# A change to a kernel

A Trainium2 kernel in raw Bass. Each change is traced through the code before it is run; then its result is given, and at the end why.

## The inputs

From the reference program:

~~~python
D_MODEL = 1024
BATCH = 1
SEQ = 2048
DEPTH = 2
DEC_BATCH = 8
DEC_SEQ = 1
PAST_LEN = 2048
PAGE_SIZE = 128
N_A = DEPTH // 2
N_B = DEPTH - N_A
N_HEADS = 16
HEAD_DIM = 64
N_KV = 2
GROUP = N_HEADS // N_KV
D_MAIN = N_HEADS * HEAD_DIM
D_RNN = D_MAIN
N_BLOCKS = 16
BLOCK_W = D_RNN // N_BLOCKS
CONV_W = 4
LRU_C = 8.0
WINDOW = 128
ROPE_THETA = 10000.0
N_MEM = 256
MEM_HEADS = 4
MEM_HD = 128
D_MEMW = MEM_HEADS * MEM_HD
D_IN = 2 * D_MAIN + 2 * D_MEMW
D_CAT = D_MAIN + D_MEMW
EPS = 1e-6
NEG = -1e30
kernel_name = "hawk_yoco_swa_sink_memxattn_step"
_drawn_inputs = setup_inputs
def setup_inputs(seed: int = 0) -> dict:
    key = jax.random.key(seed)
    ks = jax.random.split(key, 25)
    nrm = jax.random.normal
    a0 = jax.random.uniform(ks[20], (N_A, D_RNN), minval=0.9, maxval=0.999)
    return {
        'x_prompt': nrm(ks[0], (BATCH, SEQ, D_MODEL), jnp.float32),
        'x_sample': nrm(ks[1], (DEC_BATCH, DEC_SEQ, D_MODEL), jnp.float32),
        'cache_mem_k': nrm(ks[2], (DEPTH, DEC_BATCH, N_MEM, MEM_HEADS, MEM_HD), jnp.float32),
        'cache_mem_v': nrm(ks[3], (DEPTH, DEC_BATCH, N_MEM, MEM_HEADS, MEM_HD), jnp.float32),
        'state_lru_h': 0.5 * nrm(ks[4], (N_A, DEC_BATCH, D_RNN), jnp.float32),
        'state_conv': nrm(ks[5], (N_A, DEC_BATCH, CONV_W - 1, D_RNN), jnp.float32),
        'cache_win_k': nrm(ks[6], (DEC_BATCH, WINDOW, N_KV, HEAD_DIM), jnp.float32),
        'cache_win_v': nrm(ks[7], (DEC_BATCH, WINDOW, N_KV, HEAD_DIM), jnp.float32),
        'mem_prompt': nrm(ks[8], (BATCH, N_MEM, D_MODEL), jnp.float32),
        'norm_g': 1.0 + 0.05 * nrm(ks[9], (DEPTH, D_MODEL), jnp.float32),
        'w_in': nrm(ks[10], (DEPTH, D_MODEL, D_IN), jnp.float32) * D_MODEL ** -0.5,
        'w_out': nrm(ks[11], (DEPTH, D_CAT, D_MODEL), jnp.float32) * D_CAT ** -0.5,
        'mem_norm_g': 1.0 + 0.05 * nrm(ks[12], (DEPTH, D_MODEL), jnp.float32),
        'w_mem_kv': nrm(ks[13], (DEPTH, D_MODEL, 2 * D_MEMW), jnp.float32) * D_MODEL ** -0.5,
        'conv_w': nrm(ks[14], (N_A, CONV_W, D_RNN), jnp.float32) * CONV_W ** -0.5,
        'conv_b': 0.02 * nrm(ks[15], (N_A, D_RNN), jnp.float32),
        'lru_wa': nrm(ks[16], (N_A, N_BLOCKS, BLOCK_W, BLOCK_W), jnp.float32) * BLOCK_W ** -0.5,
        'lru_ba': 0.1 * nrm(ks[17], (N_A, D_RNN), jnp.float32),
        'lru_wx': nrm(ks[18], (N_A, N_BLOCKS, BLOCK_W, BLOCK_W), jnp.float32) * BLOCK_W ** -0.5,
        'lru_bx': 0.1 * nrm(ks[19], (N_A, D_RNN), jnp.float32),
        'lru_lambda': jnp.log(a0) - jnp.log1p(-a0),
        'kv_norm_g': 1.0 + 0.05 * nrm(ks[21], (D_MODEL,), jnp.float32),
        'w_kv': nrm(ks[22], (D_MODEL, 2 * N_KV * HEAD_DIM), jnp.float32) * D_MODEL ** -0.5,
        'sinks': 0.5 * nrm(ks[23], (N_B, N_HEADS), jnp.float32),
        'final_g': 1.0 + 0.05 * nrm(ks[24], (D_MODEL,), jnp.float32),
    }
def setup_inputs(seed=0):
    import zlib
    import numpy as np
    out = dict(_drawn_inputs(seed))
    spreads = {}
    factors = {}
    for name, (base, spread) in spreads.items():
        noise = np.random.default_rng([zlib.crc32(name.encode()), seed]).standard_normal(out[name].shape)
        drawn = base * np.exp(spread * noise) if base else spread * noise
        out[name] = __import__('jax').numpy.asarray(drawn.astype(out[name].dtype))
    for name, factor in factors.items():
        out[name] = (out[name] * factor).astype(out[name].dtype)
    return out
~~~

## The kernel

This version passes the check below. Parts that the changes do not touch are left out, as marked.

~~~python
import numpy as np
import concourse.bass as bass
from concourse import mybir
from contextlib import ExitStack
F32 = mybir.dt.float32
F32R = mybir.dt.float32r
ALU = mybir.AluOpType
ACT = mybir.ActivationFunctionType
AX_X = mybir.AxisListType.X
D = 1024
KT = D // 128
T = 2048
# ... lines 13 to 16 left out
NCH = T // CH
# ... lines 18 to 21 left out
NMH = 4
# ... lines 23 to 40 left out
class Mem:
    def __init__(self, nc, ctx):
# ... lines 43 to 96 left out
        self.kmt_d = nc.dram_tensor("kmt_scratch", (128, NMH * M), F32).ap()
# ... lines 98 to 106 left out
def start(nc, m, sem, A, outs):
# ... lines 108 to 128 left out
    kmt, vm = m.at("kmt0", [128, NMH, M], V0 + 40992), m.at("vm0", [128, 2, DMEM], V0 + 45088)
# ... lines 130 to 425 left out
def items(nc, m, sem, l, A, st, prior=None):
    P = f"it{l}_"
    names = ("w_hi w_lo b_done g_done b_free g_free kv_ld s_done m_ready e_done p_ready t_done pta_ready "
             "ptv_ready o_done z_ready gz_free n_done n_free zeros").split()
    names += ("ach uc_ready ri_done q2_ready sq_ready a_ready" if l == 0 else
              "cs_ld q_ready d_ready es_done x_cur kc_ld k_ready v_tr v_ready wk_t wk_r wk_out").split()
    B = {n: 0 for n in names}
    if l == 0:
        S = {n: sem(P + n) for n in names}
        loaded, row_stored = ([sem(f"{P}{n}{p}") for p in range(2)] for n in ("w_loaded", "row_stored"))
        stored = [sem(f"{P}stored{p}") for p in range(4)]
    else:
        S = {n: prior["S"][n] if n in prior["S"] else st[n] if n in st else sem(P + n) for n in names}
        loaded, row_stored, stored = prior["loaded"], prior["row_stored"], prior["stored"]
        B.update({n: NCH * NI for n in ("b_done", "g_done", "b_free", "g_free", "z_ready", "gz_free")},
                 **{n: NI for n in ("n_done", "n_free")}, w_hi=KT * NI, w_lo=KT * NI,
                 **{n: NCH * NMH for n in ("s_done", "m_ready", "p_ready", "t_done", "pta_ready", "ptv_ready", "o_done")},
                 e_done=4 * NCH * NMH, zeros=1, **st["ended"])
# ... lines 444 to 446 left out
    after = lambda n, count: (S[n], B[n] + count)
# ... lines 448 to 462 left out
    else:
# ... lines 464 to 466 left out
        kmt, vm = buf("kmt", [128, NMH, M], 41984), buf("vm", [128, 2, DMEM], 46080)
# ... lines 468 to 474 left out
    row_bank = {"kv": S3, "mem": S3, "main": S3 if l == 0 else T1}
    NP = (NI - NMH) // 2
    NW = NI + l
    first = {"kv": 0, "mem": l, "main": l + NMH}
    G = NMH * NCH
    def item(kind, i, p):
        return 2 * i + p + first[kind]
    def proj(kind, i, p, c):
        return NCH * item(kind, i, p) + c
    def chunk(kind, i, p, c):
        return NCH * (item(kind, i, p) - l) + c
    def before(i, p, c, n=1):
# ... lines 487 to 498 left out
    halves = (range(0, KT // 2), range(KT // 2, KT))
    def weights_act(act, w, ks=range(KT)):
        act.wait_ge(loaded[w % 2], loaded_0 + 16 * (w // 2 + 1))
        for k in ks:
            nc.scalar.activation(m.w_hi[w % 2][:, k, :], m.w_raw[w % 2][:, k, :], ACT.Copy,
                                 scale=m.prm[:, k, gain(w):gain(w) + 1]).then_inc(S["w_hi"], 1)
    def weights_low(v, w, ks=range(KT)):
        if w and 0 in ks:
            v.wait_ge(S["n_done"], B["n_done"] + w + 1)
        for k in ks:
            v.wait_ge(S["w_hi"], B["w_hi"] + KT * w + k + 1)
            nc.vector.scalar_tensor_tensor(m.w_lo[w % 2][:, k, :], m.w_raw[w % 2][:, k, :], m.prm[:, k, gain(w):gain(w) + 1],
                                           m.w_hi[w % 2][:, k, :].bitcast(F32), ALU.mult, ALU.subtract).then_inc(S["w_lo"], 1)
    def project(pe, kind, i, p, b, c, ready=None):
        ps, w = (PB, PG)[b], item(kind, i, p)
# ... lines 514 to 524 left out
    def project_samples(pe, kind, w):
        ps = row_bank[kind][:, 0:256]
        pe.wait_ge(S["n_free"], B["n_free"] + w + 1)
# ... lines 528 to 539 left out
    def evac_samples(act, kind, w):
# ... lines 541 to 544 left out
        nc.scalar.activation(row[w % 2][0:n, :], row_bank[kind][0:n, 0:256], ACT.Copy).then_inc(S["n_free"], 1)
    def store_samples(s, kind, w):
        n = 2 * NS if w == 0 else 128
        s.wait_ge(S["n_free"], B["n_free"] + w + 2)
        s.dma_start(m.srow_d[0:n, 256 * w:256 * w + 256], row[w % 2][0:n, :]).then_inc(row_stored[w % 2], 16)
    def of_samples(do, eng, kind, i, p):
        w = item(kind, i, p)
# ... lines 552 to 572 left out
    def store_z(s, kind, i, p, c):
        g = chunk(kind, i, p, c)
        s.wait_ge(S["z_ready"], B["z_ready"] + g + 1)
        s.dma_start(m.z_d[item(kind, i, p) - l, :, c * CH:(c + 1) * CH], gz[g % NG][:, :]).then_inc(stored[g % NG], 16)
# ... lines 577 to 640 left out
    def mem_act(act, between=None):
        for q, (i, p, c) in enumerate(MEM):
# ... lines 643 to 652 left out
            if c in (1, 2):
                weights_act(act, item("mem", i, p) + 1, halves[c - 1])
# ... lines 655 to 663 left out
    def mem_dve(v, chn):
        for q, (i, p, c) in enumerate(MEM):
# ... lines 666 to 671 left out
            if c in (2, 3):
                weights_low(v, item("mem", i, p) + 1, halves[c - 2])
    def mem_sp(s):
        for q, (i, p, c) in enumerate(MEM):
            if c == 0:
                w = item("mem", i, p)
# ... lines 678 to 698 left out
    def lru_pe(pe):
        for q in range(NL + 1):
            if q < NL:
                project(pe, "main", *LRU[q][:2], 0, q % 4)
# ... lines 703 to 706 left out
            if q < NL:
                project(pe, "main", *LRU[q][:2], 1, q % 4)
            if q == 0:
                mem_values(pe, *MEM[-1])
            if q < NL and q % 4 == 1:
                of_samples(project_samples, pe, "main", *LRU[q][:2])
# ... lines 713 to 727 left out
    def lru_act(act, ahead):
        chn = Chain(act, S["ach"])
        for q in range(NL + 2):
# ... lines 731 to 735 left out
            if q % 4 in (1, 2) and q < NL - 4:
                weights_act(act, item("main", *LRU[q][:2]) + 1, halves[q % 4 - 1])
            if q < NL:
                c = q % 4
                evac_branch(act, "main", *LRU[q], u_sb[:, 3 + c * CH:3 + (c + 1) * CH])
            if 1 <= q <= NL:
                lru_tanh(act, chn, q - 1)
            if q < NL:
                ahead["tiles_act"](act, q)
                evac_gate(act, "main", *LRU[q])
            ahead["weights_act"](act, q)
# ... lines 747 to 750 left out
            if q < NL and q % 4 == 1:
                of_samples(evac_samples, act, "main", *LRU[q][:2])
    def lru_conv(v, chn, q):
# ... lines 754 to 757 left out
        v.wait_ge(S["b_free"], B["b_free"] + proj("main", i, p, c) + 2)
# ... lines 759 to 770 left out
    def lru_scan(v, chn, q):
# ... lines 772 to 776 left out
        gate_result(v, "main", i, p, c, hh[c % 2][:, :])
        if c == NCH - 1:
            nc.vector.tensor_copy(m.out_t[:, 2 * i + p, 0:1], hh[c % 2][:, CH - 1:CH])
    def lru_dve(v, chn, ahead):
        for q in range(NL + 2):
# ... lines 782 to 786 left out
            if 1 <= q <= NL:
                gate_product(v, "main", *LRU[q - 1])
# ... lines 789 to 794 left out
            if q % 4 in (2, 3) and q < NL - 4:
                weights_low(v, item("main", *LRU[q][:2]) + 1, halves[q % 4 - 2])
# ... lines 797 to 802 left out
    def lru_sp(s, ahead):
        for q in range(NL + 2):
# ... lines 805 to 807 left out
            if q < NL and q % 4 == 0:
                i, p, c = LRU[q]
                w = item("main", i, p)
# ... lines 811 to 813 left out
                if q == 0:
                    s.wait_ge(S["p_ready"], B["p_ready"] + G)
                    load_bd(s, 0, 0)
                if (i, p) != (NP - 1, 1):
                    if q >= 4:
                        s.wait_ge(S["ri_done"], B["ri_done"] + q)
                    load_bd(s, i + p, 1 - p)
            if q == 0:
                store_z(s, "mem", *MEM[-2])
                store_z(s, "mem", *MEM[-1])
            if q >= 2:
                store_z(s, "main", *LRU[q - 2])
            if q < NL and q % 4 == 1:
                of_samples(store_samples, s, "main", *LRU[q][:2])
    def kv_flip(pe, c):
        pe.wait_ge(S["g_free"], B["g_free"] + c + 2)
        if c:
            pe.wait_ge(S["v_ready"], B["v_ready"] + c)
        for t in range(4):
            last = nc.tensor.transpose(T0[:, t * 128:(t + 1) * 128], vT[:, t * 128:(t + 1) * 128], m.ident[:, :])
        last.then_inc(S["v_tr"], 1)
    def kv_pe(pe, ready, free):
        for c in range(NCH):
            project(pe, "kv", 0, 0, 0, c, ready)
            free(pe, c)
            project(pe, "kv", 0, 0, 1, c)
            if c:
                kv_flip(pe, c - 1)
            if c == 1:
                of_samples(project_samples, pe, "kv", 0, 0)
    def kv_end_pe(pe):
        kv_flip(pe, NCH - 1)
        pe.wait_ge(S["k_ready"], B["k_ready"] + NCH)
        nc.tensor.transpose(T1[:, 0:128], kT[:, TT * 128:(TT + 1) * 128], m.ident[:, :]).then_inc(S["wk_t"], 1)
    def kv_act(act, behind):
        for c in range(NCH):
            if c:
                act.wait_ge(S["k_ready"], B["k_ready"] + c)
            evac_branch(act, "kv", 0, 0, c, kraw[:, :])
            act.wait_ge(S["g_done"], B["g_done"] + c + 1)
            if c:
                act.wait_ge(S["v_tr"], B["v_tr"] + c)
            nc.scalar.activation(vT[:, :], PG, ACT.Copy).then_inc(S["g_free"], 1)
            behind(act, c)
            if c:
                kv_values(act, c - 1)
            if c in (1, 2):
                weights_act(act, 1, halves[c - 1])
            if c == 1:
                of_samples(evac_samples, act, "kv", 0, 0)
    def kv_values(act, c):
        act.wait_ge(S["v_tr"], B["v_tr"] + c + 1)
        nc.scalar.activation(kV[:, 4 * c + 1:4 * c + 5, :], T0.rearrange("p (t e) -> p t e", t=4), ACT.Copy).then_inc(S["v_ready"], 1)
    def kv_end_act(act):
        kv_values(act, NCH - 1)
        act.wait_ge(S["wk_t"], B["wk_t"] + 1)
        nc.scalar.activation(wk[:, :], T1[:, 0:128], ACT.Copy).then_inc(S["wk_r"], 1)
    def kv_dve(v, chn):
        for c in range(NCH):
            v.wait_ge(S["b_free"], B["b_free"] + c + 2)
            chn.link(nc.vector.stream_shuffle(krot[:, :], kraw[:, :], PAIRS))
            v.wait_ge(S["kc_ld"], B["kc_ld"] + 16 * (c + 1))
            nc.vector.tensor_tensor(kraw[:, :], kraw[:, :], kcs[:, 0, :], ALU.mult)
            chn.link(nc.vector.tensor_tensor(krot[:, :], krot[:, :], kcs[:, 1, :], ALU.mult))
            nc.vector.tensor_tensor(kT[:, 128 + c * CH:128 + (c + 1) * CH], kraw[:, :], krot[:, :], ALU.add).then_inc(S["k_ready"], 1)
            if c in (2, 3):
                weights_low(v, 1, halves[c - 2])
    def kv_sp(s, outs):
        for c in range(NCH):
            if c:
                s.wait_ge(S["k_ready"], B["k_ready"] + c)
            s.dma_start(kcs[:, :, :], A["rope"][:, :, c * CH:(c + 1) * CH]).then_inc(S["kc_ld"], 16)
            if c == 1:
                of_samples(store_samples, s, "kv", 0, 0)
        s.wait_ge(S["wk_r"], B["wk_r"] + 1)
        s.dma_start(outs["wk_p"][0].rearrange("w g d -> w (g d)"), wk[:, :]).then_inc(S["wk_out"], 16)
        s.dma_start(outs["wv_p"][0].rearrange("w g d -> w (g d)"), kV[:, TT, :]).then_inc(S["wk_out"], 16)
    NQ = NCH * 2 * NP
    ipc = lambda q: (q // 8, q // 4 % 2, q % 4)
    def swa_flip(pe, q):
# ... lines 894 to 901 stand in the diff
        last.then_inc(S["t_done"], 1)
    def swa_scores(pe, q):
        c = q % NCH
        pe.wait_ge(S["q_ready"], B["q_ready"] + q + 1)
        if q:
            pe.wait_ge(S["m_ready"], B["m_ready"] + G + q)
        else:
            pe.wait_ge(S["z_ready"], B["z_ready"] + G)
            pe.wait_ge(S["n_free"], B["n_free"] + NMH + 3)
            pe.wait_ge(S["zeros"], B["zeros"] + 2)
            pe.wait_ge(S["k_ready"], B["k_ready"] + NCH)
            pe.wait_ge(S["v_ready"], B["v_ready"] + NCH)
        for t in range(4):
            for h in range(2):
                last = nc.tensor.matmul(m.bank[2 + 2 * h + t // 2][:, (t % 2) * 256:(t % 2 + 1) * 256],
                                        qf[q % 2][64 * h:64 * h + 64, t * 128:(t + 1) * 128],
                                        kT[64 * h:64 * h + 64, (4 * c + t) * 128:(4 * c + t + 2) * 128], start=True, stop=True)
        last.then_inc(S["s_done"], 1)
    def swa_values(pe, q):
        c = q % NCH
        pe.wait_ge(S["ptv_ready"], B["ptv_ready"] + G + q + 1)
        for t in range(4):
            for kt in range(2):
                for h in range(2):
                    last = nc.tensor.matmul(T0[64 * h:64 * h + 64, t * 128:(t + 1) * 128], kV[:, 4 * c + t + kt, 64 * h:64 * h + 64],
                                            PTs[:, h, kt, t * 128:(t + 1) * 128], start=(kt == 0), stop=(kt == 1))
        last.then_inc(S["o_done"], 1)
    def swa_pe(pe, tail):
        for q in range(NQ + 2):
            if q < NQ:
                project(pe, "main", *ipc(q)[:2], 0, q % 4)
            if q == 0:
                mem_flip(pe, *MEM[-1])
            if q >= 2:
                swa_flip(pe, q - 2)
            if 1 <= q <= NQ:
                swa_scores(pe, q - 1)
            if q < NQ:
                project(pe, "main", *ipc(q)[:2], 1, q % 4)
            else:
                tail(pe, q - NQ)
            if q == 0:
# ... lines 944 to 950 stand in the diff
        if q:
            act.wait_ge(S["t_done"], B["t_done"] + G + q)
        nc.scalar.activation(X[:, :, :], s_cur, ACT.Copy).then_inc(S["x_cur"], 1)
    def swa_exp(act, q):
        act.wait_ge(S["m_ready"], B["m_ready"] + G + q + 1)
        for j in range(8):
            e = nc.scalar.activation(X[:, j, :], X[:, j, :], ACT.Exp, bias=negm[:, j:j + 1], accum_out=rs[:, j:j + 1])
        e.then_inc(S["e_done"], 1)
        act.wait_ge(S["d_ready"], B["d_ready"] + q + 1)
        nc.scalar.activation(es, es, ACT.Exp).then_inc(S["es_done"], 1)
    def swa_act(act, ahead):
        for q in range(NQ + 2):
            if q == 0:
                mem_exp(act, *MEM[-1])
            if q < NQ:
                if q >= 1:
                    act.wait_ge(S["q_ready"], B["q_ready"] + q)
                evac_branch(act, "main", *ipc(q), qraw[:, :], SWA_SCALE)
            if 1 <= q <= NQ:
                swa_current(act, q - 1)
                ahead["weights_act"](act, q)
                swa_exp(act, q - 1)
            ahead["tiles_act"](act, q)
            if q < NQ:
                evac_gate(act, "main", *ipc(q))
# ... lines 976 to 984 stand in the diff
        if q:
            v.wait_ge(S["o_done"], B["o_done"] + G + q)
        for h in range(2):
            for a in range(2):
                r = nc.vector.tensor_tensor(PTs[:, h, a, :].rearrange("p (t k) -> p t k", t=4),
                                            (T0, T1)[h].rearrange("p (t k) -> p t k", t=4),
                                            m.tmask[:, a, :].unsqueeze(1).broadcast_to([128, 4, 128]), ALU.mult)
        r.then_inc(S["ptv_ready"], 1)
    def swa_rope(v, chn, q):
        x, y = qraw[:, :], qf[q % 2][:, :]
        v.wait_ge(S["b_free"], B["b_free"] + proj("main", *ipc(q)) + 2)
        if q >= 2:
            v.wait_ge(S["s_done"], B["s_done"] + G + q - 1)
        chn.link(nc.vector.stream_shuffle(y, x, PAIRS))
        v.wait_ge(S["cs_ld"], B["cs_ld"] + 16 * (q + 1))
        nc.vector.tensor_tensor(x, x, cs[:, 0, :], ALU.mult)
        chn.link(nc.vector.tensor_tensor(y, y, cs[:, 1, :], ALU.mult))
        nc.vector.tensor_tensor(y, x, y, ALU.add).then_inc(S["q_ready"], 1)
    def swa_max(v, chn, q):
        p, c = q // 4 % 2, q % NCH
        if c == 0:
            nc.vector.tensor_copy(sk[p][:, 0:1], m.sink_bc[:, q // 4:q // 4 + 1])
            chn.link(nc.vector.tensor_copy(sk[p][:, 1:2], m.sink_bc[:, 8 + q // 4:9 + q // 4]))
            chn.link(nc.vector.tensor_scalar(nsk[p], sk[p], -1.0, None, ALU.mult))
        v.wait_ge(S["x_cur"], B["x_cur"] + q + 1)
        pick = m.pick[:, :].bitcast(mybir.dt.int32)
        if c == 0:
            halves = X[:, :, :].rearrange("p (h t) k -> p h t k", h=2)
            prev = s_prev.rearrange("p (h t) k -> p h t k", h=2)
            for h in range(2):
                nc.vector.copy_predicated(halves[:, h, 0, :], pick, m.neg.broadcast_to([128, 128]))
                r = nc.vector.copy_predicated(halves[:, h, 1:4, :], pick.unsqueeze(1).broadcast_to([128, 3, 128]), prev[:, h, 1:4, :])
        else:
            r = nc.vector.copy_predicated(X[:, :, :], pick.unsqueeze(1).broadcast_to([128, 8, 128]), s_prev)
        chn.link(r)
        chn.link(nc.vector.tensor_reduce(mx[:, :], X[:, :, :], AX_X, ALU.max, negate=True))
        nc.vector.tensor_tensor(negm.rearrange("p (h t) -> p h t", h=2), mx.rearrange("p (h t) -> p h t", h=2), bc(nsk[p], 4), ALU.min).then_inc(S["m_ready"], 1)
        v.wait_ge(S["m_ready"], B["m_ready"] + G + q + 1)
        nc.vector.tensor_tensor(es.rearrange("p (h t) -> p h t", h=2), negm.rearrange("p (h t) -> p h t", h=2),
                                bc(sk[p], 4), ALU.add).then_inc(S["d_ready"], 1)
    def swa_norm(v, chn, q):
        v.wait_ge(S["e_done"], B["e_done"] + NCH * NMH * 4 + q + 1)
        v.wait_ge(S["es_done"], B["es_done"] + q + 1)
        chn.link(nc.vector.tensor_tensor(sden, rs[:, :], es[:, :], ALU.add))
        chn.link(nc.vector.reciprocal(rinv[:, :], sden))
        nc.vector.tensor_tensor(X[:, :, :], X[:, :, :], bc(rinv, 128), ALU.mult).then_inc(S["p_ready"], 1)
    def swa_result(v, q):
        v.wait_ge(S["o_done"], B["o_done"] + G + q + 1)
        gate_result(v, "main", *ipc(q), T0)
    def swa_dve(v, chn, ahead):
        for q in range(NQ + 2):
            if q == 0:
                mem_head(v, chn, G - 1)
            if q >= 2:
                swa_weights(v, q - 2)
            if q < NQ:
                swa_rope(v, chn, q)
            if 1 <= q <= NQ:
                swa_max(v, chn, q - 1)
            if q == 0:
                mem_result(v, *MEM[-1])
            if q >= 2:
                swa_result(v, q - 2)
            if 1 <= q <= NQ:
                swa_norm(v, chn, q - 1)
# ... lines 1050 to 1057 stand in the diff
                s.wait_ge(S["q_ready"], B["q_ready"] + q)
            else:
                s.wait_ge(S["s_done"], B["s_done"] + G)
                s.wait_ge(S["m_ready"], B["m_ready"] + G)
            s.dma_start(cs[:, :, :], A["rope"][:, :, q % 4 * CH:(q % 4 + 1) * CH]).then_inc(S["cs_ld"], 16)
        for q in range(NQ + 2):
            ahead["weights_sp"](s, q)
            if q < NQ and q % 4 == 0 and q < NQ - 4:
                w = item("main", *ipc(q)[:2])
                s.wait_ge(S["g_done"], B["g_done"] + NCH * w)
                load_w(s, w + 1)
            if q == 0:
                table(0)
                store_z(s, "mem", *MEM[-2])
                store_z(s, "mem", *MEM[-1])
            if q + 1 < NQ:
                table(q + 1)
            ahead["tiles_sp"](s, q)
# ... lines 1076 to 1082 stand in the diff
            act.sem_inc(S[n], 1)
    def free_gate(v):
        v.sem_inc(S["gz_free"], 1)
    def z_all_stored(eng):
        for p in range(NG):
            eng.wait_ge(stored[p], stored_0[p] + 16 * (NCH * NI // NG))
    def rows_all_stored(s):
        for p in range(2):
            s.wait_ge(row_stored[p], row_stored_0 + 16 * ((NW + 1 - p) // 2))
    return dict(S=S, after=after, z_all_stored=z_all_stored, rows_all_stored=rows_all_stored, G=G, NG=NG, NQ=NQ, NW=NW, PB=PB, PG=PG, loaded=loaded, stored=stored, row_stored=row_stored, load_w=load_w, z_stored=z_stored,
                weights_low=weights_low, weights_act=weights_act, free_banks=free_banks, free_gate=free_gate,
                mem_pe=mem_pe, mem_act=mem_act, mem_dve=mem_dve, mem_sp=mem_sp,
                lru_pe=lru_pe, lru_act=lru_act, lru_dve=lru_dve, lru_sp=lru_sp,
                swa_pe=swa_pe, swa_act=swa_act, swa_dve=swa_dve, swa_sp=swa_sp,
                kv_pe=kv_pe, kv_end_pe=kv_end_pe, kv_act=kv_act, kv_end_act=kv_end_act, kv_dve=kv_dve, kv_sp=kv_sp,
                kmt=kmt, vm=vm, zeroed=u_sb if l == 0 else (kT, kV))
def samples(nc, m, sem, l, A, outs, it, prior=None):
    P = f"sm{l}_"
    names = "rows_ld rows_tr rows_ev k_ld v_ld qd_zero qd_r sc_d mx_r ex_d pr_r pt_d pt_e pv_d pv_e ov_d zs_r".split()
    signals = {n: sem(P + n) for n in names} if l == 0 else prior["signals"]
    rows_ld, rows_tr, rows_ev, k_ld, v_ld, qd_zero, qd_r, sc_d, mx_r, ex_d, pr_r, pt_d, pt_e, pv_d, pv_e, ov_d, zs_r = (signals[n] for n in names)
    one, all_, n1, nz = 32 * l, 16 * NS * l, l, 3 * l
    N = NMH * NS
    V, H = m.V0 + 50176, m.V0 + (16384 if l == 0 else 32768)
    NR_ = NI + l
    rows = m.at(P + "rows", [128, 256 * NR_], H)
    qd = m.at(P + "qd", [128, N * N], H)
    places = [(m.HI3, m.LO3)[b // 4] + 4096 * (b % 4) if l == 0 else m.V0 + 4096 * b for b in range(NS)]
    kb = [m.at(P + f"k{b}", [128, NMH, M], places[b]) for b in range(NS)]
    vb = [m.at(P + f"v{b}", [128, 2, DMEM], places[b]) for b in range(NS)]
    z2 = m.at(P + "z2", [128, NI, 40], V, F32R)
    zs_hi, zs_lo = z2[:, :, 0:NS], z2[:, :, 32:32 + NS]
    pT = m.at(P + "pT", [128, 2, 128], V + 1920)
    pr, ov = m.at(P + "pr", [128, M], m.V0 + 41984), m.at(P + "ov", [128, 2, DMEM], m.V0 + 41984)
    gz = m.at(P + "gz", [128, NI, NS], V + 2944)
    st = m.at(P + "st", [128, 16], V + 3328)
    A6, A7 = m.bank[6], m.bank[7]
    flip = A6[:, 0:2 * NI * NS].rearrange("p (n b s) -> p n b s", n=NI, b=2)
    u = m.bs[:, NMH:NI, :]
    if l == 0:
        gate_ld, gate_uc, gate_d, gate_sum, gate_th, gate_arg, gate_ex, q2_r, q2_sq, st_t, st_e, st_out = (sem(P + s) for s in
            "gate_ld gate_uc gate_d gate_sum gate_th gate_arg gate_ex q2_r q2_sq st_t st_e st_out".split())
        a = lambda name, k: m.at(P + name, [128, KT, NS], H + 12288 + 256 * k)
        uc, t1, thr, thi, ea, et, m1, a2, q2, h = (a(s, k) for k, s in enumerate(("uc", "t1", "thr", "thi", "ea", "et", "m1", "a2", "q2", "h")))
        bd = m.at(P + "bd", [128, KT, 2, 64], m.V0 + 46080)
        states = m.at(P + "states", [20, D], m.V0 + 46080)
        R, I = (A7[:, 64 * b:64 * b + 64].rearrange("p (k s) -> p k s", k=KT) for b in range(2))
        stt = m.prm[:, :, R_ST:R_ST + 24].rearrange("p k (s c) -> p k s c", c=3)
        col = lambda j: bc(m.prm[:, :, j], NS)
        dv = lambda j: bc(m.dvp[:, :, j], NS)
    else:
        win_ld, win_v, win_cs, win_new, win_q, win_sc, win_st, win_tr, win_mx, win_ex, win_pr, win_ptd, win_pt, win_pv, win_out = (sem(P + s) for s in
            "win_ld win_v win_cs win_new win_q win_sc win_st win_tr win_mx win_ex win_pr win_ptd win_pt win_pv win_out".split())
        kw = m.at(P + "kw", [128, NS, W], m.LO3 + 4096)
        vw = m.at(P + "vw", [128, NS, 128], m.LO3 + 8192)
        a = lambda name, shape, k: m.at(P + name, shape, m.LO3 + 12288 + 512 * k)
        q0, qr, q1, qs = (a(n, [128, KT + 1, NS], k) for k, n in zip((0, 1, 2, 7), ("q0", "qr", "q1", "qs")))
        vn = m.at(P + "vn", [NS, 128], V + 3392)
        cs = m.at(P + "cs", [128, 2], m.LO3 + 12288 + 512 * 3 + 384)
        sT, wp, wpT = (a(n, [128, 128], 4 + k) for k, n in enumerate(("sT", "wp", "wpT")))
        W4, W5 = m.bank[4], m.bank[5]
    def sp(s, step):
        if step == 0:
            it["rows_all_stored"](s)
            s.wait_ge(*it["after"]("z_ready", NI * NCH))
            it["z_all_stored"](s)
            s.dma_start(rows[0:2 * NS, 0:256], m.srow_d[0:2 * NS, 0:256]).then_inc(rows_ld, 16)
            s.dma_start(rows[:, 256:256 * NR_], m.srow_d[:, 256:256 * NR_]).then_inc(rows_ld, 16)
            for b in range(NS):
                s.dma_start(kb[b][:, :, :], A["cache_mem_k"][l, b]).then_inc(k_ld, 16)
            if l == 0:
                for q, w in enumerate(("lru_wa", "lru_wx")):
                    for r in range(2):
                        s.dma_start(bd[64 * r:64 * r + 64, :, q, :], A[w][0].rearrange("(k r) c d -> r c k d", r=2)[r]).then_inc(gate_ld, 16)
                s.dma_start(outs["conv_s"][0, :, 0:2, :], A["state_conv"][0, :, 1:3, :]).then_inc(st_out, 16)
            else:
                s.dma_start(kw[:, :, 0:W - 1], A["cache_win_k"][:, :, 1:W]).then_inc(win_ld, 16)
                s.dma_start(vw[0:W - 1, :, :], A["cache_win_v"][:, 1:W].rearrange("b w g d -> w b (g d)")).then_inc(win_ld, 16)
                s.dma_start(cs[:, :], A["rope"][:, :, T], allow_slow_non_contiguous=True).then_inc(win_cs, 16)
        if step == 2:
# ... lines 1163 to 1187 left out
    def pe(pe, step):
# ... lines 1189 to 1257 left out
        if step == 5:
            pe.wait_ge(pv_e, 2 * n1 + 2)
            for s in range(2):
                for h in range(NMH):
# ... lines 1262 to 1268 left out
    def act(act, step):
        if step == 0:
            act.wait_ge(rows_tr, n1 + 1)
            nc.scalar.activation(m.bs[:, :, :], flip[:, :, 0, :], ACT.Copy)
            if l == 1:
                nc.scalar.activation(q0[:, 0:KT, :], flip[:, NMH:NI, 0, :], ACT.Copy)
# ... lines 1275 to 1297 left out
    def dve(v, c, step):
        tt = nc.vector.tensor_tensor
        if step == 0:
# ... lines 1301 to 1320 left out
            for j in range(4):
                for s in range(2):
                    o = 256 * j + 132 * s
                    r = nc.vector.tensor_copy(qd[:, o:o + 100:33], m.bs[:, 0:NMH, 4 * s + j])
            r.then_inc(qd_r, 1)
        if step == 1:
# ... lines 1327 to 1352 left out
            if l == 0:
# ... lines 1354 to 1358 left out
                tt(m.zs[:, NMH:NI, :], gz[:, NMH:NI, :], h[:, :, :], ALU.mult).then_inc(zs_r, 1)
# ... lines 1360 to 1374 left out
        if step == 4:
            if l == 1:
                v.wait_ge(win_pv, 1)
                tt(m.zs[:, NMH:NI, :], gz[:, NMH:NI, :], W4[:, 0:64].rearrange("p (b j) -> p j b", b=NS), ALU.mult).then_inc(zs_r, 1)
            v.wait_ge(pv_d, n1 + 1)
            nc.vector.tensor_copy(ov[:, 1, :], A7[:, :]).then_inc(pv_e, 1)
        if step == 5:
            v.wait_ge(ov_d, n1 + 1)
            for s in range(2):
                for e in range(NMH):
# ... lines 1385 to 1394 left out
def output(nc, m, sem, l, A, outs, it, sm, prior=None):
    P = f"op{l}_"
    V0 = m.V0
    after, NW = it["after"], it["NW"]
# ... lines 1399 to 1436 left out
    def weights_act(act, g):
        act.wait_ge(w_ld[g], w_0 + 16)
        for k in range(4 * g, 4 * g + 4):
            nc.scalar.activation(m.wo_hi[:, k, :], m.wo_raw[:, k, :], ACT.Copy).then_inc(whi, 1)
# ... lines 1441 to 1479 left out
    def ahead_weights_act(act, q):
        if 29 <= q <= 31:
            weights_act(act, q - 29)
# ... lines 1483 to 1488 left out
    ahead = dict(weights_sp=ahead_weights_sp, tiles_sp=ahead_tiles_sp, rows_sp=ahead_rows_sp, weights_act=ahead_weights_act,
# ... lines 1490 to 1597 left out
    def flip(pe, u):
# ... lines 1599 to 1601 left out
        else:
            pe.wait_ge(*after("n_free", NW + 1))
# ... lines 1604 to 1629 left out
    def half(pe, t, h):
# ... lines 1631 to 1635 left out
        if t == 1 and h == 0:
            pe.wait_ge(*(after("a_ready", 32) if l == 0 else after("m_ready", it["G"] + it["NQ"])))
# ... lines 1638 to 1673 left out
def build(nc, A, outs):
    with ExitStack() as ctx:
# ... lines 1676 to 1702 left out
        with nc.Block() as block:
# ... lines 1704 to 1737 left out
            def _(act):
                it0["free_banks"](act)
                st["scalar"](act)
                it0["weights_act"](act, 0)
# ... lines 1742 to 1744 left out
                def last(act):
                    it1["weights_act"](act, 0)
# ... lines 1747 to 1755 left out
            def _(v):
# ... lines 1757 to 1759 left out
                it0["weights_low"](v, 0)
# ... lines 1761 to 1763 left out
                op0["vector"](v, c, lambda v: it1["weights_low"](v, 0))
# ... lines 1765 to 1793 left out
_OUTS = [("y_p", (1, T, D)), ("y_s", (NS, 1, D)), ("mem_k", (2, 1, M, NMH, 128)), ("mem_v", (2, 1, M, NMH, 128)),
# ... lines 1795 to 1808 left out
def columns(l):
    mem = [np.concatenate([np.arange(128) + o + 128 * j for o in (2 * D, 2 * D + DMEM)]) for j in range(NMH)]
# ... lines 1811 to 1817 left out
def kernel(**inputs):
# ... lines 1819 to 1829 left out
    ranks = [[D + 128 * k + np.arange(128) for k in range(NMH)] + r for r in ([128 * k + np.arange(128) for k in range(8)], heads)]
# ... lines 1831 to 1846 left out
~~~

## The check

Each version is built for the chip and then run in the instruction-level simulator with its race detector on. The run must end, and the outputs must be finite and agree with the reference within bounds. A version can fail by a data race, a semaphore race, a deadlock, NaN or inf, wrong values, a read of memory that it has not written, or a refusal by the build. The simulator fills memory that was never written with NaN and refuses most reads of bytes that still belong to an earlier tile.

## Change 1, to the kernel above

~~~diff
--- before.py
+++ after.py
@@ -894,8 +894,8 @@
         pe.wait_ge(S["p_ready"], B["p_ready"] + G + q + 1)
         if q:
             pe.wait_ge(S["z_ready"], B["z_ready"] + G + q)
-        if q % 4 == 0 and q < NQ - 4:
-            pe.wait_ge(S["n_free"], B["n_free"] + NMH + q // 4 + 4)
+        if q == 0 or (q % 4 == 3 and q < NQ - 8):
+            pe.wait_ge(S["n_free"], B["n_free"] + NMH + (q + 1) // 4 + 4)
         for h in range(2):
             for t in range(4):
                 last = nc.tensor.transpose((T0, T1)[h][:, t * 128:(t + 1) * 128], X[:, 4 * h + t, :], m.ident[:, :])
@@ -944,7 +944,7 @@
                 mem_values(pe, *MEM[-1])
             if q >= 2:
                 swa_values(pe, q - 2)
-            if q < NQ and q % 4 == 1:
+            if q < NQ and q % 4 == 0:
                 of_samples(project_samples, pe, "main", *ipc(q)[:2])
     def swa_current(act, q):
         act.wait_ge(S["s_done"], B["s_done"] + G + q + 1)
@@ -976,9 +976,9 @@
             if q == 0:
                 mem_flip_act(act, *MEM[-1])
                 act.wait_ge(S["o_done"], B["o_done"] + G)
-            if q % 4 in (1, 2) and q < NQ - 4:
-                weights_act(act, item("main", *ipc(q)[:2]) + 1, halves[q % 4 - 1])
-            if q < NQ and q % 4 == 1:
+            if q % 4 in (0, 1) and q < NQ - 4:
+                weights_act(act, item("main", *ipc(q)[:2]) + 1, halves[q % 4])
+            if q < NQ and q % 4 == 0:
                 of_samples(evac_samples, act, "main", *ipc(q)[:2])
     def swa_weights(v, q):
         v.wait_ge(S["t_done"], B["t_done"] + G + q + 1)
@@ -1050,8 +1050,8 @@
             ahead["dve"](v, q)
             if q < NQ:
                 gate_product(v, "main", *ipc(q))
-            if q % 4 in (2, 3) and q < NQ - 4:
-                weights_low(v, item("main", *ipc(q)[:2]) + 1, halves[q % 4 - 2])
+            if q % 4 in (1, 2) and q < NQ - 4:
+                weights_low(v, item("main", *ipc(q)[:2]) + 1, halves[q % 4 - 1])
     def swa_sp(s, ahead):
         def table(q):
             if q:
@@ -1076,7 +1076,7 @@
             ahead["rows_sp"](s, q)
             if q >= 2:
                 store_z(s, "main", *ipc(q - 2))
-            if q < NQ and q % 4 == 1:
+            if q < NQ and q % 4 == 0:
                 of_samples(store_samples, s, "main", *ipc(q)[:2])
     def free_banks(act):
         for n in ("b_free", "g_free", "n_free"):
~~~

### Trace

**Step 1. The hunks.**
- `swa_flip`: the `n_free` wait moves from query chunks with `q % 4 == 0` to chunk 0 and chunks with `q % 4 == 3`, with a new threshold. It guards T0/T1.
- `swa_pe`: `project_samples` moves from trip 4k+1 to trip 4k. It writes `row_bank["main"]`, which is T1 for l = 1.
- `swa_act`: `weights_act` moves from trips 4k+1, 4k+2 to 4k, 4k+1, and `evac_samples` to 4k. Touches `w_hi`, `row`, `n_free`.
- `swa_dve`: `weights_low` moves from 4k+2, 4k+3 to 4k+1, 4k+2. Touches `w_lo`, `n_done`.
- `swa_sp`: `store_samples` moves to 4k. Touches `srow_d`, `row_stored`.

**Step 2. Constants.** `gz[:, NMH:NI, :]` is multiplied by `h` of KT = 8 blocks, so NI = 12, NP = 4, NQ = 32, NW = 13. Main item k is w = 5 + k, k = 0..7. `free_banks` supplies one initial `n_free`. The body of `of_samples` is left out. The output flip of layer 0 waits for `NW + 1`, the rows plus the initial one; in layer 1, 13 rows plus the initial one make 14 the total.

**Step 3. Which row belongs to main item k?** The passing flip(4k) waits for 4 + k + 4 = k + 8, whereas row w = 5 + k alone would give k + 7. The passing `swa_scores(0)` waits for 7, before any main row in PE order, so rows 0..5 are evacuated by then. `weights_low(w)` waits for `n_done` w + 1, so row w itself must precede the low pass of w. All three agree with one reading: item w handles row w + 1, item 0 handles two rows, the last item none. Main item k then handles row 6 + k, with k = 0..6, and `n_free` reaches k + 8 after it. The apparent disagreement is resolved.

**Step 4. Flip thresholds.** PE trip q runs project, `swa_flip(q-2)`, `swa_scores(q-1)`, project, `swa_values(q-2)`, then the row.
- k = 0: the row is at trip 0. Trip 1 has no flip. Trip 2 runs flip(0), which waits for 4 + 0 + 4 = 8. That is exactly row 6.
- k = 3: the row is at trip 12. The next flip is flip(11) at trip 13: (11 + 1)//4 = 3, threshold 11 = k + 8.
- k = 6: the row is at trip 24, then flip(23); 23 < 24 admits it, threshold 14 = k + 8. flip(27) is excluded, and item 7 has no row.

Every row has its guard on the first following flip, and no threshold exceeds what ACT will have supplied.

**Step 5. Is T1 free when the row is written at trip 4k, k ≥ 1?** The last T1 writer is flip(4k-2) in the same trip. Its reader is `swa_weights(4k-2)` on DVE, ending with `r.then_inc(S["ptv_ready"], 1)`. `swa_values(4k-2)` waits `G + q + 1` on that semaphore before the row. Values go to T0, not T1. So the row is ordered after the T1 read, and evacuation is ordered before flip(4k-1) by step 4.

**Step 6. Trip 0, the special case.** Formerly the first row followed `swa_scores(0)`, which waits `S["z_ready"], B["z_ready"] + G`, the end of `mem_result`. Now it follows `mem_values(pe, *MEM[-1])` directly. Could T1 still hold the last mem output while DVE reads it?

The bank of that output is in left-out lines. Facts at hand: mem rows use S3, scores(0) writes banks 2 to 5 and carries the `z_ready` wait itself, while flip(0) skips it by `if q:`. Transposed probabilities of M = 256 by 512 queries fill two banks, and two evacuation signals exist, `pta_ready` and `ptv_ready`. A mem output in an S bank fits the wait in scores(0); an output in T0 would not meet the row either. An output in T1 would race. The printed lines show no such use, so this remains an open risk and not a finding.

**Step 7. Load and weight slots.** SP at trip 4k waits `g_done` for NCH*w and issues `load_w(s, w + 1)`. For k = 0, w = 5, the threshold is 20: all items 0..4 are projected, including item 4, the previous user of slot 6 % 2 = 0. `weights_act` then waits `loaded[w % 2]`, so overwriting `w_hi[0]` comes after item 4's reads through the load. A middle trip, k = 3: w = 8 loads item 9 into slot 1 after item 7 has finished at trip 11. Good too.

**Step 8. Does the row still find its weights?** The operand waits inside `project_samples` are left out. Formerly the first ACT half also directly preceded `evac_samples` on the in-order ACT queue, and the second half followed it. After the shift, trip 4k has half 0 then evacuation, trip 4k+1 has half 1. The relation of row to halves is the same at every k, so no wait on the second half is newly moved ahead of an evacuation. The load comes earlier in SP's order than the row's store.

**Step 9. DVE.** Half 0 of `weights_low(w+1)` at 4k+1 waits `n_done` for row w + 1, issued by PE at trip 4k, and `w_hi` from ACT trip 4k. Half 1 at 4k+2 uses ACT trip 4k+1. For k = 0: `w_hi` half 0 at ACT 0, low at DVE 1; half 1 at ACT 1, low at DVE 2. Item 6 is projected only from trip 4. Last: k = 6, trips 25 and 26, both below 28. The halves index is 0, 1 in each place.

**Step 10. Is a cycle possible?** At trip 4k ACT blocks on the load, then on `n_done`. PE's row needs `swa_values(4k-2)`, hence `swa_weights(4k-2)`, the first DVE act of that trip. The PE work before it needs ACT only up to this trip's earlier evacuations. SP issues the load before `table(4k+1)`, whose wait is `q_ready` 4k+1 from rope(4k), and before `store_z(4k-2)`. Its last act, `store_samples`, waits for `n_free` from ACT trip 4k, which needs nothing later on SP. At trip 0, `table(0)` and the two mem stores need `s_done`, `m_ready`, `z_ready` of the mem phase, and ACT waits `o_done` G from `mem_values`, which PE issues before the row. No cycle closes.

**Step 11. Guards at the end.** Trip 32 has q % 4 == 0, but `q < NQ` blocks rows, evacuation and stores alike, and `q < NQ - 4` blocks the weights. The three row counts match across PE, ACT and SP. Operands are the same tiles as before, so engine and memory legality is unchanged; PE writes PSUM and ACT copies it out.

**Step 12. Weighing.** The shift is uniform over four engines and the flip guard was re-derived with the right counts, trip 0 included. The riskiest new access is the T1 write at trip 0, ordered by `mem_values` if the mem output is not in T1. For later trips `pe.wait_ge(S["ptv_ready"], B["ptv_ready"] + G + q + 1)` closes it. A pass is the forecast; a failure would most likely be a race on T1 at trip 0.

Verdict before the run: it passes the check (chance of passing: 78 in 100).

### Result

The version passed the check. It also gave the right result on a Trainium2 chip.

## Why change 1 passed

A near version deadlocked:

~~~text
DeadlockException: Deadlock detected!
simulate(): machine quiescent with 33 timeline(s) still parked — deadlock:
  core 0 I-1163: parked on SemWait { wait: SyncWait { sync_type: semaphore, id: 213, ant_name: Some("op0_whi"), wait_mode: sem_ge_imm, wait_value: Some(13), wait_reg: None }, receive_overhead_ns: 35 }
  core 0 I-17006: parked on SemWait { wait: SyncWait { sync_type: semaphore, id: 155, ant_name: Some("it0_n_free"), wait_mode: sem_ge_imm, wait_value: Some(27), wait_reg: None }, receive_overhead_ns: 29 }
[cut]
~~~

From that version to this one:

~~~diff
--- before.py
+++ after.py
@@ -895,5 +895,5 @@
         if q:
             pe.wait_ge(S["z_ready"], B["z_ready"] + G + q)
-        if q == 0 or (q % 4 == 3 and q < NQ - 4):
+        if q == 0 or (q % 4 == 3 and q < NQ - 8):
             pe.wait_ge(S["n_free"], B["n_free"] + NMH + (q + 1) // 4 + 4)
         for h in range(2):
~~~

The row projection, moved to trips with `q % 4 == 0`, writes T1, and `swa_flip` writes T1 again, so each flip after a row must wait until ACT has evacuated it. The place most easily broken is the last threshold. For l = 1, `B["n_free"]` is NI = 12. The one increment from `free_banks` plus 12 + 13 rows give 26 in all, or B + 14.

Row 6 + k, written at trip 4k, brings the count to B + k + 8. The wait in flip(4k − 1) asks for `NMH + (q + 1) // 4 + 4` = k + 8; flip(0) asks for 8. The last row, at trip 24, is guarded by flip(23) with 14, and `q < NQ - 8` admits no later flip.

The near version had `q < NQ - 4`, which also admits flip(27): 4 + 7 + 4 = 15, so 12 + 15 = 27. Its message names exactly `it0_n_free` with `wait_value: Some(27)`, one more than the program ever supplies. Nothing after that point on PE can issue. The parked `op0_whi` wait is likely a consequence. The deciding rule, that a wait must not exceed the increments supplied, comes from the code; the message confirms the number.

The trace in hindsight. The forecast was right. Step 4 decided it: it ran the guard for k = 0, 3 and 6, found 8, 11 and 14, and noted that flip(27) is excluded; step 2 had counted 14 as the total. 

Step 3's mapping of item to row rests on the left-out body of `of_samples`; the 27 in the near run fits it. Step 6 left open whether the last mem output lies in T1, and steps 8 and 10 leaned on left-out operand waits. The pass, with the race detector on, settles those doubts for the simulated program.

To carry over. When a row's write to a shared PSUM bank moves by a trip, recount the bound of the guard as well as its threshold: the last admitted wait must ask for no more than the initial credit plus all rows.
